# A change to a kernel

A Trainium2 kernel in raw Bass. Each change is traced through the code before it is run; then its result is given, and at the end why.

## The inputs

From the reference program:

~~~python
D_MODEL = 1024
BATCH = 1
SEQ = 256
DEPTH = 2
CTX_LEN = 256
GRID_W = 64
N_EVEN = (DEPTH + 1) // 2
N_ODD = DEPTH // 2
A_GROUPS = 4
A_GROUP_DIM = 128
A_WIDTH = A_GROUPS * A_GROUP_DIM
A_CHUNK = 128
B_HEADS = 4
B_HEAD_DIM = 128
B_WIDTH = B_HEADS * B_HEAD_DIM
B_CONV = 3
GDN_CHUNK = 64
AB_SPLITS = (A_WIDTH, 2 * A_WIDTH, 2 * A_WIDTH + 3 * B_WIDTH, 2 * A_WIDTH + 4 * B_WIDTH,
             2 * A_WIDTH + 4 * B_WIDTH + 2 * B_HEADS)
AB_IN = 2 * A_WIDTH + 4 * B_WIDTH + 4 * B_HEADS
AB_MIX = A_WIDTH + B_WIDTH
C_HEADS = 8
C_NOPE = 128
C_ROPE = 64
C_VDIM = 128
C_Q_LORA = 384
C_KV_LORA = 256
C_IN = C_Q_LORA + C_KV_LORA + C_ROPE
Q_BLOCK = 128
ROPE_THETA = 10000.0
D_FF = 2816
FFN_CONV = 3
EPS = 1e-6
DEPTH_2 = 1
HEAD_DIM = 64
MIX_WIDTH = D_MODEL
N_HEADS_A = (MIX_WIDTH // 2) // HEAD_DIM
N_HEADS_B = (MIX_WIDTH // 2) // HEAD_DIM
D_NOPE = HEAD_DIM
D_ROPE = HEAD_DIM // 2
KV_RANK = 2 * HEAD_DIM
V_DIM = HEAD_DIM
IDX_HEADS = 8
IDX_DIM = HEAD_DIM
TOPK_MAX = 256
def setup_inputs(seed=0):
    out = dict(first_inputs(seed))
    for name, value in second_inputs(seed + 1).items():
        if name != "x":
            out[name + "_2"] = value
    return out
def setup_inputs(seed=0):
    import zlib
    import numpy as np
    out = dict(_drawn_inputs(seed))
    spreads = {}
    factors = {'a_ln_g': 5.429,
     'a_ln_b': 7.828,
     'b_norm_g': 3.759,
     'mla_q_norm_g': 8.0,
     'mla_kv_norm_g': 4.925,
     'kv_norm_g_2': 8.0,
     'norm_cross_g_2': 8.0,
     'norm_mem_g_2': 8.0,
     'norm_mlp_g_2': 9.67,
     'norm_final_g_2': 7.434}
    for name, (base, spread) in spreads.items():
        noise = np.random.default_rng([zlib.crc32(name.encode()), seed]).standard_normal(out[name].shape)
        drawn = base * np.exp(spread * noise) if base else spread * noise
        out[name] = __import__('jax').numpy.asarray(drawn.astype(out[name].dtype))
    for name, factor in factors.items():
        out[name] = (out[name] * factor).astype(out[name].dtype)
    return out
~~~

## The kernel

This version passes the check below. Parts that the changes do not touch are left out, as marked.

~~~python
import math
from contextlib import ExitStack
import concourse.bass as bass
from concourse import mybir
P = 128
D = 1024
KC = D // P
SEQ = 256
T2 = 2 * SEQ
D_FF = 2816
FC = D_FF // P
D_FF_2 = 4096
# ... lines 13 to 44 left out
B0, T0 = {}, {}
_b = _t = 0
for _name, _nb, _nt in STAGES:
    B0[_name], T0[_name] = _b, _t
# ... lines 49 to 51 left out
NORMS = [("n1_0", 8, T2), ("n2_0", 8, T2), ("n1_1", 8, T2), ("cq", 3, SEQ), ("ckv", 2, T2), ("mem", 8, SEQ), ("n2_1", 8, SEQ), ("mix", 8, SEQ),
         ("final1", 8, SEQ), ("kv2", 1, SEQ), ("cross", 8, SEQ), ("mlp", 8, SEQ), ("final2", 8, SEQ)]
NORM_I = {n: i for i, (n, _, _) in enumerate(NORMS)}
SPLIT = {"n1_0", "n2_0", "n1_1", "cq", "ckv", "n2_1", "mix", "cross", "mem", "mlp"}
MODULATED = {"n1_0": (0, 0), "n2_0": (0, 3), "n1_1": (1, 0), "n2_1": (1, 3)}
SUMMED = ("n2_0", "n1_1", "n2_1", "mix", "final1", "cross", "mlp", "final2")
EARLY = KC - 2
# ... lines 59 to 64 left out
for _name, _nc, _ in NORMS:
# ... lines 66 to 82 left out
def tables():
# ... lines 84 to 89 left out
    for d in range(2):
        for s in (1, 2, 4, 8, 16, 32):
            pair = (jh // (2 * s)) == (ih // (2 * s))
            lo, hi = (jh // s) % 2, (ih // s) % 2
# ... lines 94 to 120 left out
def lay_out(a):
# ... lines 122 to 131 left out
    def blocks(w, pad=0):
        b = tiles(w, pad)
        m, _, k, _ = b.shape
# ... lines 135 to 158 left out
    uq = a["mla_w_uq"][0].reshape(384, 8, 192)
# ... lines 160 to 173 left out
    assert [len(s) for s in stream] == [n for _, n, _ in STAGES]
# ... lines 175 to 202 left out
DONE_BLOCK, DONE_TILE = {}, {}
# ... lines 204 to 220 left out
        elif name in ("in2_v", "xv"):
# ... lines 222 to 232 left out
def two_blocks_kernel(nc, x_in, mem_in, a_head, a_stream, cond_rows, w_stream, cols, gdn_tables, late_tables, ident, ws_t, bs_row, ln_rows, w_uk, w_uv, out):
# ... lines 234 to 237 left out
    with ctx:
        base = -(-nc.sbuf_base // 64) * 64
        end = nc.sbuf_usable_end // 32 * 32
        cursor = [base]
        def place(name, shape, dt=F32):
            size = 4
            for s in shape[1:]:
                size *= s
            size = -(-size // 32) * 32
            t = nc.alloc_sbuf_tensor_at(name, shape, dt, offset=cursor[0])
            cursor[0] += size
            assert cursor[0] <= end, (name, cursor[0] - end)
            return t
# ... lines 251 to 267 left out
        HH = place("h_high", [P, KC, T2], F32R)
        HL = place("h_low", [P, KC, T2], F32R)
        zone = cursor[0]
        cursor[0] = tmp_at
# ... lines 272 to 274 left out
        cursor[0] = after_tmp
        SQN = place("squares_n1_1", [P, KC, T2])
        cursor[0] = tmp_at + 4 * T2 * 4
        CB1 = place("cond_rows1", [P, 2, D])
        cursor[0] = tmp_at
# ... lines 280 to 283 left out
        cursor[0] = tmp_at
# ... lines 285 to 291 left out
        cursor[0] = decay_at
        VN = place("v_new", [P, 2, HEADS, P])
        SD = place("state_decayed", [P, 2, HEADS, P])
        cursor[0] = decay_at
        ONQ = place("out_squares", [P, HEADS, SEQ])
        cursor[0] = decay_at
        LNR = place("ln_rows_sb", [P, 2, 4, P])
        cursor[0] = zone
# ... lines 300 to 314 left out
        cursor[0] = inverse_at
# ... lines 316 to 318 left out
        cursor[0] = uv_at
        ACOL = place("a_cols", [P, COL_RING, 2, BLOCK])
        cursor[0] = zone + FRONT * T2 * 4
        WHF = place("w_high_front", [P, 2, BLOCK], F32R)
        WLF = place("w_low_front", [P, 2, BLOCK], F32R)
        assert cursor[0] <= uv_at
        cursor[0] = zone
        CW = place("cond_wide", [P, KC, P])
        MR = place("mod_rows", [2, 4, 256])
        assert cursor[0] <= zone + FRONT * T2 * 4
        cursor[0] = inverse_at
# ... lines 330 to 332 left out
        squares_at = cursor[0]
# ... lines 334 to 338 left out
        cursor[0] = squares_at
        SQK = place("k_squares", [P, 4, T2])
        cursor[0] = after_tmp
# ... lines 342 to 345 left out
        cursor[0] = zone
        AH0 = place("act_high0", [P, FC, T2], F32R)
        AL0 = place("act_low0", [P, FC, T2], F32R)
        PROD1 = place("mod_products1", [P, D])
# ... lines 350 to 365 stand in the diff
        cursor[0] = late
        PJ = place("proj", [P, 22, SEQ])
        VBK = place("dil_v", [P, 2, 512])
        CTK = place("c_tok", [P, 2, P])
# ... lines 370 to 382 left out
        cursor[0] = late
        QC = place("cross_q", [P, 8, SEQ])
        cursor[0] = late
        AH2 = place("act_high2", [P, 32, SEQ], F32R)
        AL2 = place("act_low2", [P, 32, SEQ], F32R)
        late_end = end - 2 * BLOCK * 4
        cursor[0] = a_ring_at
        WH2 = place("w_high2", [P, 2, BLOCK], F32R)
        cursor[0] = late_end
        WL2 = place("w_low2", [P, 2, BLOCK], F32R)
        cursor[0] = tmp_at
# ... lines 394 to 403 left out
        def lead(name):
            return 2 if B0[name] < B0["in1"] else 3
# ... lines 406 to 413 left out
        PLS = ctx.enter_context(nc.psum_tensor("proj", [P, 2, 512], F32))
        BKS = ctx.enter_context(nc.psum_tensor("bank", [P, 6, 512], F32))
        PL = [PLS[:, i, :] for i in range(2)]
        BK = [BKS[:, i, :] for i in range(6)]
        SHIFTS = (BK[1], BK[5])
        def first_bank(t):
            return BK[t] if 2 <= t < FRONT else PL[t % 2]
        ROWS = [(BK[0], BK[1]), (PL[0], PL[1])]
        SUMS = [BK[i] for i in (0, 2, 3, 4)]
        OUT_BANKS = (PL, BK[0:2])
# ... lines 424 to 429 left out
        def ltab(name, j=0, w=SEQ):
            return LTAB[:, LATE_AT[name] + j * w:LATE_AT[name] + (j + 1) * w]
        def sem(name):
            return ctx.enter_context(nc.semaphore(name))
# ... lines 434 to 439 stand in the diff
        cond_spread, shifted, shift_rows, shift_turned, mod_front, sq_added = map(
            sem, ("cond_spread", "shifted", "shift_rows", "shift_turned", "mod_front", "sq_added"))
        m_front = sem("m_front")
        w_landed = [sem(f"w_landed{i}") for i in range(4)]
        a_landed = [sem(f"a_landed{i}") for i in range(2)]
        w_high, w_low, pe_done, tile_out = map(sem, ("w_high_ready", "w_low_ready", "pe_done", "tile_out"))
        cond_ready, mod_ready, init, m_acc = map(sem, ("cond_ready", "mod_ready", "init", "m_acc"))
        rows_in = sem("rows_in")
        n_sq, n_early, n_ss, n_root, n_std, n_bc, n_xn, n_hi, n_lo = map(sem, ("n_sq", "n_early", "n_ss", "n_root", "n_std", "n_bc", "n_xn", "n_hi", "n_lo"))
        conv_mid, conv_done, silu_done, act_done, act_hi, act_lo = map(sem, ("conv_mid", "conv_done", "silu_done", "act_done", "act_hi", "act_lo"))
        dve_step, act_step = sem("dve_step"), sem("act_step")
# ... lines 451 to 453 left out
        G = {n: sem(n) for n in names}
        sc_w, sc_v, sc_s, sc_state, sc_o, sc_out, sc_sd = ([sem(f"{n}{d}") for d in range(2)] for n in (
            "scan_w", "scan_v", "scan_s", "scan_state", "scan_o", "scan_out", "scan_sd"))
        names = ("rp_m rp_d at_s at_m at_p at_n at_t at_pt at_o at_hi at_y ol_out ol_o ix_l ix_r ix_a km_zero km_done we_t we_ready ct_t ct_out "
                 "ql_m ql_out").split()
        A = {n: sem(n) for n in names}
        class Layer:
            def __init__(self, name, heads, key_tiles, per_group, a0, e0, scale):
                self.name, self.heads, self.kt, self.per, self.a0, self.e0 = name, heads, key_tiles, per_group, a0, e0
                self.n, self.scale = 2 * heads, scale
                self.banks = [BK[0], BK[1], PL[0]] if name == "cross" else [BK[0], BK[1], PL[0], PL[1]]
# ... lines 465 to 471 left out
                self.pairs = [(0, 4), (1, 5), (2, 6), (3, 7)] if name == "dsa" else [(0, 2), (1, 3), (4, 6), (5, 7)]
        MLA = Layer("mla", 8, 4, 4, 0, 0, 192 ** -0.5)
        DIL = PairLayer("dil", 16, 4, 64 ** -0.5)
        DSA = PairLayer("dsa", 24, 6, 96 ** -0.5)
# ... lines 476 to 482 stand in the diff
        MIX_ROWS = TMP[:, 0, CTX]
        ROPE2_TILES = [*range(QI, QI + 4), KI, QR, QR + 1, KRP, *range(QB, QB + 4), *range(KB, KB + 4)]
        ROPE2 = [(PJ[:, i, :], T0["in2"] + i, "32" if i in (QR, QR + 1, KRP) else "64") for i in ROPE2_TILES]
        SIDE = 16
# ... lines 487 to 489 left out
        def rope_at(m):
            return [i for i, tile_ in enumerate(ROPE2_TILES) if tile_ == m - 2]
# ... lines 492 to 524 left out
        HALVES = (slice(0, 64), slice(64, P))
# ... lines 526 to 543 left out
        def _(pe):
# ... lines 545 to 551 left out
            def free_bank(t, off=0):
                pe.wait_ge(tile_out, (t - 1 if FRONT <= t < FRONT + 2 else t + 1) + off)
# ... lines 554 to 578 left out
            def norm_sum(name, c=0, count=1):
                _, nch, width = NORMS[NORM_I[name]]
                chunks = [0, *range(EARLY, nch)] if name in SUMMED else range(nch)
# ... lines 582 to 590 left out
            def norm_spread(name):
                pe.wait_ge(n_std, NORM_I[name] + 1)
                for t in range(NORMS[NORM_I[name]][2] // P):
                    last = mm(BK[0][:, t * P:(t + 1) * P], STD[:, 8 + t:9 + t].to_broadcast([P, P]), ID[:], start=True, stop=True)
                last.then_inc(n_bc, 1)
            def norm(name):
                norm_sum(name)
                norm_spread(name)
# ... lines 599 to 915 left out
            for j in range(2):
                out_part(j, range(6, KC), LAT, KC - 1).then_inc(pe_done, 1)
# ... lines 918 to 980 left out
            def chunks(name, per, xh, xl, ready, beside=None):
                done = -1
                for m in range(dict((s, n) for s, _, n in STAGES)[name]):
                    t = T0[name] + m
                    free_bank(t)
                    for k in range(per):
                        n, w = B0[name] + (m * per + k) // 8, slice((m * per + k) % 8 * P, ((m * per + k) % 8 + 1) * P)
                        if n != done:
                            weights(n)
                            done = n
                        if m == 0:
                            pe.wait_ge(n_lo, NORM_S0[ready] + k + 1)
                        last = mm3(PL[t % 2][:, 0:xh.shape[2]], wh(n)[:, w], wl(n)[:, w], xh[:, k, :], xl[:, k, :], k == 0, k == per - 1)
                    last.then_inc(pe_done, 1)
                    if beside:
                        beside(m)
            def moving(name, xh, xl, x0, some, toks, per_tile):
                for b in some:
                    n = B0[name] + b
                    weights(n)
                    first, final = b % per_tile == 0, b % per_tile == per_tile - 1
                    for tok in range(toks):
                        t = T0[name] + (b // per_tile) * toks + tok
                        if first:
                            free_bank(t)
                        for kk in range(2):
                            k = 2 * (b % per_tile) + kk
                            x = slice(x0 + tok * P, x0 + (tok + 1) * P)
                            w = slice(kk * 512, (kk + 1) * 512)
                            o = PL[t % 2][:]
                            mm(o, xh[:, k, x], wh(n)[:, w], start=(first and kk == 0), stop=False)
# ... lines 1012 to 1018 stand in the diff
                for i in some:
                    x, t, which = tiles[i]
                    pe.wait_ge(tile_out, t + 3)
                    if i >= 2:
                        pe.wait_ge(A["rp_d"], r0 + i - 1)
                    mm(rope_bank(r0, i)[:, 0:SEQ], ltab("perm32" if which == "32" else "perm64", 0, P), x, start=True, stop=True).then_inc(A["rp_m"], 1)
            pe.wait_ge(late_in, 16)
            for b in range(2):
# ... lines 1027 to 1033 stand in the diff
                for a in range(ly.n + 3):
                    if a < ly.n:
                        if ly is MLA and a % 2 == 0:
                            if a >= nb:
                                pe.wait_ge(A["at_p"], a - nb + 2)
                            scores(a, ly.banks[a % nb:a % nb + 2])
                        elif ly is not MLA:
                            pe.wait_ge(A["at_p"], ly.a0 + max(0, a - nb + 1))
                            scores(a // 2, a % 2, ly.banks[a % nb]).then_inc(A["at_s"], 1)
# ... lines 1043 to 1048 left out
                    if a >= 3:
# ... lines 1050 to 1054 left out
                        h, qt = (p // 4 * 2 + p % 2, p // 2 % 2) if ly is MLA else (p // 2, p % 2)
                        values(h, qt, PT[:, p % 2, :, :]).then_inc(A["at_o"], 1)
            def pair_step(ly, a, scores, values):
                if a < ly.n:
# ... lines 1059 to 1061 left out
                    last.then_inc(A["at_s"], 1)
# ... lines 1063 to 1071 left out
                if 3 <= a < ly.n + 3:
# ... lines 1073 to 1080 left out
                    elif p == 0:
                        pe.wait_ge(A["at_y"], DIL.e0)
                    for i in range(2):
                        last = values(ly.pairs[e][i], p % 2, PT[:, p % 2, i * nk:(i + 1) * nk, :], nk)
                    last.then_inc(A["at_o"], 1)
# ... lines 1086 to 1095 stand in the diff
                    last = mm(BK[4 + h // 2 % 2][:, at:at + P], VT[:, k, h * P:(h + 1) * P], pt[:, k, :], start=(k == 0), stop=(k == 3))
                return last
            attend(MLA, mla_scores, mla_values)
            project("out1", LAT, SEQ, lambda k: (A["at_y"], k // 2 + 1))
            norm("n2_1")
            up(1, LAT, SEQ)
            down(1, AH1, AL1, SEQ)
            def dil_scores(h, qt, o):
                q, po = slice(qt * P, (qt + 1) * P), 64 * (h % 2)
                return mm(o, PJ[po:po + 64, QB + h // 2, q], PJ[po:po + 64, KB + h // 2, 0:(1 + qt) * P], start=True, stop=True)
            def dil_values(h, qt, pt, nk):
                po, at = 64 * (h % 2), h // 2 % 2 * SEQ + qt * P
# ... lines 1108 to 1110 left out
            r1 = len(ROPE1)
            def index_logits(b):
                for c in index_at(b):
                    qt, h = c // 8, c % 8
# ... lines 1115 to 1117 left out
                    mm(index_bank(c)[:, 0:w], PJ[po:po + 64, QI + h // 2, qt * P:(qt + 1) * P], PJ[po:po + 64, KI, 0:w], start=True, stop=True).then_inc(A["ix_l"], 1)
# ... lines 1119 to 1133 left out
            pe.wait_ge(A["rp_d"], r1 + len(ROPE2))
# ... lines 1135 to 1149 left out
            for j in range(SIDE):
                if j < 8:
                    if j == 0:
                        pe.wait_ge(n_lo, NORM_S0["mem"] + KC)
# ... lines 1154 to 1165 left out
                if j == DIL_AT:
# ... lines 1167 to 1170 left out
                    pe.wait_ge(tile_out, T0["xk"] + 2)
                if j >= DIL_AT:
                    pair_step(DIL, j - DIL_AT, dil_scores, dil_values)
            pe.wait_ge(tile_out, T0["out2"] + 2)
# ... lines 1175 to 1216 left out
            pe.wait_ge(tile_out, T0["xo"] + 2)
# ... lines 1218 to 1248 left out
        def _(sp):
# ... lines 1250 to 1322 left out
            for k in range(0, KC, 4):
                sp.wait_ge(n_xn, NORM_X0["final2"] + k + 4)
                sp.dma_start(out[:, k:k + 4, :], X[:, k:k + 4, LAT]).then_inc(out_done, 16)
            sp.wait_ge(out_done, 32)
        @block.gpsimd
        def _(pool):
# ... lines 1329 to 1447 left out
        def _(act):
# ... lines 1449 to 1461 left out
            def done(t, off=0):
                act.wait_ge(pe_done, DONE_TILE[t] + off)
# ... lines 1464 to 1481 left out
            def norm_high(name, some=None):
                width = NORMS[NORM_I[name]][2]
                if name not in SPLIT:
                    return
                parts = norm_parts(name)
                for i in some or range(len(parts)):
                    k, own = parts[i]
                    act.wait_ge(n_xn, NORM_X0[name] + i + 1)
                    if name in MODULATED:
                        layer, part = MODULATED[name]
                        act.wait_ge(*((mod_front, k // 2 + 1) if name == "n1_0" else (mod_ready, 1 if name == "n2_0" else 2)))
                        for x, s in own:
                            last = f(norm_dst(name, k, 0)[:, x], TMP[:, k, x], ACT.Identity, bias=MOD[:, layer, part, k, s:s + 1])
                        last.then_inc(n_hi, 1)
                    else:
                        f(norm_dst(name, k, 0), TMP[:, k, 0:width], ACT.Copy).then_inc(n_hi, 1)
# ... lines 1498 to 1500 left out
            def norm(name, ready):
                norm_start(name)
                for k in range(NORMS[NORM_I[name]][1]):
                    square(name, k, ready(k))
                norm_end(name)
# ... lines 1506 to 1529 left out
            def conv_in(t, k, cv, taps, width, it=0, per=0):
# ... lines 1531 to 1534 left out
                f(C1[:, k % 2, 0:width], first_bank(t)[:, 0:width], ACT.Identity, scale=C[:, ds(taps + 3 * k + 1 + 3 * per * it, 1)]).then_inc(tile_out, 1)
# ... lines 1536 to 1541 left out
            def copy_shift(g):
                act.wait_ge(shifted, g + 1)
                f(MR[0:2, g, :], SHIFTS[g % 2][0:2, 0:256], ACT.Copy).then_inc(shift_rows, 1)
# ... lines 1545 to 1547 left out
            for j in range(2):
                f(SM[:, j:j + 1], col("one"), ACT.Copy).then_inc(tile_out, 1)
# ... lines 1550 to 1577 left out
            def gate_rows():
# ... lines 1579 to 1582 left out
                f(SM[:, 2:3], col("one"), ACT.Copy).then_inc(tile_out, 1)
# ... lines 1584 to 1594 left out
            for t in range(GATES, 25):
# ... lines 1596 to 1604 left out
                elif t < GATE_AT:
                    done(t)
                    f(UV[:, t - UV_AT, :], PL[t % 2][:], ACT.Gelu).then_inc(tile_out, 1)
                else:
                    done(t)
                    f(GATE[:, t - GATE_AT, :], PL[t % 2][:], ACT.Silu).then_inc(tile_out, 1)
# ... lines 1611 to 1621 left out
            def spatial_gate(k):
                if 13 <= k < 17:
                    for t in (k - 13,):
                        act.wait_ge(G["vt_t"], t + 1)
                        f(UV[:, 4:8, t * P:(t + 1) * P], PL[t % 2][:].rearrange("p (a b) -> p a b", a=4), ACT.Copy, accum_out=SM[:, 50 + t:51 + t]).then_inc(G["vt_out"], 1)
# ... lines 1627 to 1651 left out
            for st in range(2):
                for q in range(4 if st else 0):
                    prelim_exp(1, q)
                for k in range(4, NSTEP):
# ... lines 1656 to 1659 left out
                    f(M1[x, k % 2, :, :], BK[k % 2][x, 0:4 * 64].rearrange("p (h j) -> p h j", h=HEADS), ACT.Copy).then_inc(G["lv_m1"], 1)
# ... lines 1661 to 1670 left out
                for q in range(4):
                    act.wait_ge(G["uw_ready"], 4 * st + q + 1)
                    f(UU[:, q, :, :], bank(2 + 2 * (q % 2), 4, P), ACT.Copy).then_inc(G["u_out"], 1)
# ... lines 1674 to 1683 left out
            for t in range(4):
                act.wait_ge(G["sp_y"], t + 1)
                f(HH[:, 0:4, t * P:(t + 1) * P], UV[:, 0:4, t * P:(t + 1) * P], ACT.Copy).then_inc(G["sp_hi"], 1)
            act.wait_ge(G["on_y"], 2)
            f(HH[:, 4:8, CTX], QKV[:, 8:12, CTX], ACT.Copy).then_inc(G["on_hi"], 1)
# ... lines 1689 to 1692 left out
            for p in range(2):
                act.wait_ge(G["on_y"], 3 + p)
                f(HH[:, 4 + 2 * p:6 + 2 * p, LAT], QKV[:, 8 + 2 * p:10 + 2 * p, LAT], ACT.Copy).then_inc(G["on_hi"], 1)
            residuals("out0", 1, "n2_0")
            def up(layer, ah, width):
# ... lines 1698 to 1707 left out
                def high(p, i):
                    act.wait_ge(act_done, FC * layer + p + 1 + 2 * i)
                    f(ahf[:, ds(p * width + 2 * width * i, width)], A32[:, 0:width], ACT.Copy).then_inc(act_hi, 1)
# ... lines 1711 to 1739 left out
            def copy_to(name, flat, width):
                def evac(s, i):
                    done(T0[name] + s, 4 * i)
                    f(flat[:, ds(s * width + 4 * width * i, width)], PL[(T0[name] + s) % 2][:, 0:width], ACT.Copy).then_inc(tile_out, 1)
# ... lines 1744 to 1746 left out
            norm_high("n1_1", range(KC, KC + 3))
            for m, o in enumerate([CQ[:, 0, :], CQ[:, 1, :], CQ[:, 2, :], CKV[:, 0, :], CKV[:, 1, :], KR[:]]):
                split(B0["in1"] + m + lead("in1"))
                if m == 2:
                    norm_high("n1_1", range(KC + 4, 2 * KC))
                done(T0["in1"] + m)
                f(o, PL[(T0["in1"] + m) % 2][:, 0:o.shape[1]], ACT.Copy).then_inc(tile_out, 1)
                if m == 0:
                    norm_high("n1_1", range(KC + 3, KC + 4))
                if m == 2:
                    norm_start("cq")
                    for k in range(3):
                        square("cq", k, (tile_out, T0["in1"] + k + 3))
                if m == 3:
                    norm_root("cq")
                if m == 4:
                    norm_high("cq")
                    norm_start("ckv")
# ... lines 1765 to 1782 stand in the diff
                if j == 6:
# ... lines 1784 to 1793 stand in the diff
                    if 2 <= a < ly.n + 2:
                        p = a - 2
                        act.wait_ge(A["at_t"], ly.a0 + p + 1)
                        if ly.a0 + p >= 2:
                            act.wait_ge(A["at_o"], ly.a0 + p - 1)
                        f(PT[:, p % 2, 0:ly.kt, :], BK[2 + p % 2][:, 0:w].rearrange("p (k q) -> p k q", k=ly.kt), ACT.Copy).then_inc(A["at_pt"], 1)
                    if a < ly.n:
# ... lines 1801 to 1804 left out
                        f(PB[:, r, 0:w], ly.banks[a % len(ly.banks)][:, 0:w], ACT.Exp, scale=STD[:, 10 + a % 2:11 + a % 2] if ly is CRS else ly.scale, bias=SM[:, 20 + r:21 + r], accum_out=SM[:, 24 + r:25 + r]).then_inc(A["at_p"], 1)
                    if a >= ly.lag and (a - ly.lag) % ly.per == 0:
                        e = (a - ly.lag) // ly.per
                        act.wait_ge(A["at_o"], ly.a0 + ly.per * (e + 1))
                        f(out_chunks(HH, e), out_bank(e), ACT.Copy).then_inc(A["at_hi"], 1)
            def pair_step(ly, a, out_bank, out_chunk):
                if 2 <= a < ly.n + 2:
# ... lines 1812 to 1815 left out
                    f(PT[:, p % 2, 0:2 * nk, :], BK[2 + p % 2][:, 0:2 * nk * P].rearrange("p (k q) -> p k q", k=2 * nk), ACT.Copy).then_inc(A["at_pt"], 1)
# ... lines 1817 to 1823 left out
                if ly is DSA and a >= 5 and a % 2 == 1 and (a - 5) // 2 < 4:
# ... lines 1825 to 1828 left out
                    f(OL[:, e % 2, :, :], BK[4 + e % 2][:, 0:T2].rearrange("p (i q) -> p i q", i=2), ACT.Copy).then_inc(A["ol_out"], 1)
                if a >= ly.lag and (a - ly.lag) % ly.per == 0:
# ... lines 1831 to 1835 left out
                    f(out_chunk(HH, e), out_bank(e), ACT.Copy).then_inc(A["at_hi"], 1)
# ... lines 1837 to 1840 left out
            for m in range(22):
                split(B0["in2"] + m + lead("in2"))
                if m not in UNTURNED:
                    done(T0["in2"] + m)
                    if m - 1 in UNTURNED:
                        act.wait_ge(tile_out, T0["in2"] + m + 2)
                    f(PJ[:, m, :], PL[(T0["in2"] + m) % 2][:, 0:SEQ], ACT.Copy).then_inc(tile_out, 1)
# ... lines 1848 to 1855 left out
                if m == 2:
                    act.wait_ge(n_bc, NORM_I["mix"] + 2)
                    f(MIX_ROWS, BK[0][:, CTX], ACT.Copy).then_inc(mix_rows, 1)
# ... lines 1859 to 1867 left out
            for b in range(4):
# ... lines 1869 to 1871 left out
                if b == 3:
                    for m in range(2):
                        t = T0["in2_v"] + m
                        done(t)
                        f(VBK[:, m, :], PL[t % 2][:], ACT.Identity, scale=STD[:, 10 + m:11 + m]).then_inc(tile_out, 1)
                    act.wait_ge(A["ct_t"], 1)
                    f(CTK[:], BK[5][:, 0:SEQ].rearrange("p (k c) -> p k c", k=2), ACT.Copy).then_inc(A["ct_out"], 1)
                index_relu(b)
            for j in range(SIDE):
                if j < 8:
                    split(B0["xk"] + j + lead("xk"))
                    done(T0["xk"] + j)
                    f(KCR[:, j, :], PL[(T0["xk"] + j) % 2][:, 0:SEQ], ACT.Copy).then_inc(tile_out, 1)
                else:
                    split(B0["xv"] + j - 8 + lead("xv"))
                    if j % 4 == 3:
                        for m in (2 * (j // 12), 2 * (j // 12) + 1):
                            t = T0["xv"] + m
                            done(t)
                            f(VC[:, m % 2, m // 2 * 512:(m // 2 + 1) * 512], PL[t % 2][:], ACT.Copy).then_inc(tile_out, 1)
                index_relu(4 + j)
                if j < 4:
                    for h in (2 * j, 2 * j + 1):
                        act.wait_ge(A["ql_m"], h + 1)
                        f(QL[:, h, :], latent_bank(h)[:, 0:SEQ], ACT.Copy).then_inc(A["ql_out"], 1)
# ... lines 1897 to 1901 left out
            for s in range(8):
                split(B0["xq"] + s + lead("xq"))
                done(T0["xq"] + s)
                f(QC[:, s, :], PL[(T0["xq"] + s) % 2][:, 0:SEQ], ACT.Copy).then_inc(tile_out, 1)
# ... lines 1906 to 1910 left out
            def up2_tile(s, i):
# ... lines 1912 to 1915 left out
                f(C1[:, s % 2, 0:SEQ], PL[t % 2][:, 0:SEQ], ACT.Relu).then_inc(tile_out, 1)
                act.wait_ge(tile_out, t + 3 + 4 * i)
# ... lines 1918 to 1927 left out
        def _(dve):
# ... lines 1929 to 1934 left out
            def low(n, off=0):
                if n >= NBLK:
                    return
                dve.wait_ge(w_high, n + 1 + off)
                v.tensor_tensor(wl(n), RAW[:, n % 4, :], wh(n), ALU.subtract).then_inc(w_low, 1)
# ... lines 1940 to 1953 left out
            def norm(name, beside=None):
                i = NORM_I[name]
                width = NORMS[i][2]
                parts = norm_parts(name)
                norm_factor(name)
                dve.wait_ge(n_bc, i if name == "final2" else i + 1)
                layer, part = MODULATED.get(name, (0, 0))
                def low_part(j):
                    k, own = parts[j]
                    dve.wait_ge(n_hi, NORM_S0[name] + j + 1)
                    if name in MODULATED:
                        for x, s in own:
                            last = v.scalar_tensor_tensor(norm_dst(name, k, 1)[:, x], TMP[:, k, x], MOD[:, layer, part, k, s:s + 1], norm_dst(name, k, 0)[:, x],
                                                          ALU.add, ALU.subtract)
                    else:
                        last = v.tensor_tensor(norm_dst(name, k, 1), TMP[:, k, 0:width], norm_dst(name, k, 0), ALU.subtract)
                    last.then_inc(n_lo, 1)
                for j, (k, own) in enumerate(parts):
                    src = norm_src(name, k)
                    o = TMP[:, k, 0:width] if name in SPLIT else src
                    if name in MODULATED:
                        for x, s in own:
                            ins = v.scalar_tensor_tensor(o[:, x], src[:, x], GM[:, layer, part // 3, k, s:s + 1], BK[0][:, x], ALU.mult, ALU.mult)
                    else:
                        gain = {"cq": "mla_q", "ckv": "mla_kv"}.get(name, name)
                        ins = v.scalar_tensor_tensor(o, src, col(gain, k), BK[0][:, 0:width], ALU.mult, ALU.mult)
                    ins.then_inc(n_xn, 1)
                    if name in SPLIT and j:
                        low_part(j - 1)
                    if beside:
                        beside(j)
                if name in SPLIT:
                    low_part(len(parts) - 1)
# ... lines 1987 to 1997 left out
            def conv(t, k, cv, taps, width, it=0, per=0):
                n = width // SEQ
                o = C1[:, k % 2, 0:width].rearrange("p (s t) -> p s t", s=n)
                dve.wait_ge(tile_out, t + 3 + per * it)
# ... lines 2002 to 2004 left out
            def add(name, m, gate, width, it=0, per=0):
                t = T0[name] + m
                blocks = DONE_TILE[T0[name] + 1] - DONE_TILE[T0[name]]
                dve.wait_ge(pe_done, DONE_TILE[t] + blocks * per * it)
# ... lines 2009 to 2016 left out
                last.then_inc(tile_out, 1)
# ... lines 2018 to 2117 left out
            for t in range(GATES, 24):
# ... lines 2119 to 2137 left out
                if t == 16:
# ... lines 2139 to 2150 left out
                    v.tensor_tensor(BR, by_k, by_q, ALU.subtract).then_inc(G["g_cum"], 1)
# ... lines 2152 to 2208 left out
            for st in range(2):
# ... lines 2210 to 2251 left out
                for k in range(2):
                    n = 2 * st + k
                    if n:
                        for d in range(2):
                            q = 2 * chunk_tile(k, d) + d
                            dve.wait_ge(sc_w[d], n)
                            v.tensor_tensor(VN[:, d, :, :], UU[:, q, :, :], bank(d, 4, P), ALU.subtract).then_inc(sc_v[d], 1)
# ... lines 2259 to 2274 left out
            v.tensor_tensor(HL[:, 4:8, CTX], QKV[:, 8:12, CTX], HH[:, 4:8, CTX], ALU.subtract).then_inc(G["y_b"], 1)
            out_factor(1)
            out_norm(1)
            for p in range(2):
                dve.wait_ge(G["on_hi"], 2 + p)
                v.tensor_tensor(HL[:, 4 + 2 * p:6 + 2 * p, LAT], QKV[:, 8 + 2 * p:10 + 2 * p, LAT], HH[:, 4 + 2 * p:6 + 2 * p, LAT], ALU.subtract).then_inc(G["y_b"], 1)
# ... lines 2281 to 2286 left out
            def up(layer, ah, al, width):
# ... lines 2288 to 2298 left out
                def low_part(p, i):
                    dve.wait_ge(act_hi, FC * layer + p + 1 + 2 * i)
                    o = ds(p * width + 2 * width * i, width)
                    v.tensor_tensor(alf[:, o], A32[:, 0:width], ahf[:, o], ALU.subtract).then_inc(act_lo, 1)
# ... lines 2303 to 2335 left out
            def down(layer, width):
                name = f"dn{layer}"
                if layer == 0:
                    for m in range(KC):
# ... lines 2340 to 2351 left out
                        low(B0[name] + 3 * m + 2 + lead(name))
# ... lines 2353 to 2355 left out
                for m in range(KC + 1):
                    if m < KC:
                        for k in range(3):
                            low(B0[name] + 3 * m + k + lead(name))
                    if m:
                        dve.wait_ge(n_hi, NORM_S0["mix"] + m)
                        v.scalar_tensor_tensor(norm_dst("mix", m - 1, 1), X[:, m - 1, LAT], MIX_GAIN[:, m - 1:m], norm_dst("mix", m - 1, 0), ALU.mult, ALU.subtract).then_inc(n_lo, 1)
                    if m < KC:
                        add(name, m, 11, width)
            def rest(name, first=0, last=None):
                for b in range(first, last or next(n for s, n, _ in STAGES if s == name)):
                    low(B0[name] + b + lead(name))
            project("out0", T2, 2)
            norm("n2_0")
            up(0, AH0, AL0, T2)
            dve.wait_ge(m_acc, 2 + 2 * (MOD_IN + MOD_UP))
            link(modulation(A_FIRST + MOD_IN, MOD_UP))
            down(0, T2)
            dve.wait_ge(mod_ready, 2)
            norm("n1_1", lambda j: low(B0["in1"] + 2 + (j > KC)) if j in (KC, KC + 4) else None)
# ... lines 2376 to 2385 stand in the diff
                    cos, sin = ("cm", "sm") if which == "m" else ("c" + which, "s" + which)
                    dve.wait_ge(A["rp_m"], r0 + i + 1)
                    v.tensor_tensor(RT[:, i % 2, :], rope_bank(r0, i)[:, 0:SEQ], ltab(sin), ALU.mult)
                    link(v.tensor_tensor(x, x, ltab(cos), ALU.mult))
# ... lines 2390 to 2396 stand in the diff
                    w = ly.kt * P
                    if a < ly.n:
                        r = a % 3
                        dve.wait_ge(A["at_s"], ly.a0 + a + 1)
                        link(v.tensor_reduce(SM[:, 16 + r:17 + r], ly.banks[a % len(ly.banks)][:, 0:w], AXES.X, ALU.max))
# ... lines 2402 to 2411 left out
                    if a >= ly.lag and (a - ly.lag) % ly.per == 0:
                        e = (a - ly.lag) // ly.per
                        dve.wait_ge(A["at_hi"], ly.e0 + e + 1)
                        v.tensor_tensor(out_chunks(HL, e), out_bank(e), out_chunks(HH, e), ALU.subtract).then_inc(A["at_y"], 1)
            def pair_step(ly, a, out_bank, out_chunk, mask):
                if a < ly.n:
                    r, w = a % 3, (1 + a % 2) * P
                    sx = SX[:, a % 2, :, 0:w]
                    dve.wait_ge(A["at_s"], ly.a0 + a + 1)
# ... lines 2421 to 2430 left out
                if a >= ly.lag and (a - ly.lag) % ly.per == 0:
                    e = (a - ly.lag) // ly.per
                    dve.wait_ge(A["at_hi"], ly.e0 + e + 1)
                    v.tensor_tensor(out_chunk(HL, e), out_bank(e), out_chunk(HH, e), ALU.subtract).then_inc(A["at_y"], 1)
# ... lines 2435 to 2442 left out
            for m in range(22):
# ... lines 2444 to 2453 left out
                if m in UNTURNED:
                    dve.wait_ge(pe_done, DONE_TILE[T0["in2"] + m])
                    dve.wait_ge(tile_out, T0["in2"] + m + 2)
                    v.tensor_tensor(PJ[:, m, :], PL[(T0["in2"] + m) % 2][:, 0:SEQ], MIX_ROWS, ALU.mult).then_inc(tile_out, 1)
# ... lines 2458 to 2460 left out
                for k in range(4 * (m - 20), 4 * (m - 20) + 4):
                    x = X[:, k, LAT]
                    v.scalar_tensor_tensor(x, x, col("final1", k), BK[0][:, LAT], ALU.mult, ALU.mult).then_inc(n_xn, 1)
            def index_sum(b):
                for c in index_at(b):
                    qt, h = c // 8, c % 8
# ... lines 2467 to 2509 left out
            def unscaled(name, then):
                for m in range(KC + 1):
# ... lines 2512 to 2514 left out
                    if m:
                        dve.wait_ge(n_hi, NORM_S0[then] + m)
                        v.scalar_tensor_tensor(norm_dst(then, m - 1, 1), X[:, m - 1, LAT], col(then, m - 1), norm_dst(then, m - 1, 0), ALU.mult, ALU.subtract).then_inc(n_lo, 1)
# ... lines 2518 to 2528 left out
            def up2_tile(s, i):
                low(B0["up2"] + s + lead("up2"), 4 * i)
                dve.wait_ge(tile_out, T0["up2"] + s + 3 + 4 * i)
# ... lines 2532 to 2536 left out
                v.tensor_tensor(alf[:, o], square, ahf[:, o], ALU.subtract).then_inc(act_lo, 1)
# ... lines 2538 to 2548 left out
            def add_scaled(m, i=0):
                t = T0["dn2"] + m
                dve.wait_ge(pe_done, DONE_TILE[t] + 8 * i)
                dve.wait_ge(dn_scaled, m + 1 + 2 * i)
                v.tensor_tensor(TMP[:, 6, CTX], PL[t % 2][:, CTX], TMP[:, 5, CTX], ALU.mult).then_inc(dn_scaled, 1)
                dve.wait_ge(dn_scaled, m + 2 + 2 * i)
                o = XF[:, ds(m * T2 + SEQ + 2 * T2 * i, SEQ)]
                v.tensor_tensor(o, o, TMP[:, 6, CTX], ALU.add).then_inc(tile_out, 1)
# ... lines 2557 to 2578 left out
~~~

## The check

Each version is built for the chip and then run in the instruction-level simulator with its race detector on. The run must end, and the outputs must be finite and agree with the reference within bounds. A version can fail by a data race, a semaphore race, a deadlock, NaN or inf, wrong values, a read of memory that it has not written, or a refusal by the build. The simulator fills memory that was never written with NaN and refuses most reads of bytes that still belong to an earlier tile.

## Change 1, to the kernel above

~~~diff
--- before.py
+++ after.py
@@ -350,16 +350,25 @@
         cursor[0] = zone
         LTAB = place("late_tab", [P, NLATE])
         late = cursor[0]
+        KR = place("kr", [P, T2])
+        MQ = place("mla_q", [P, 4, SEQ])
+        MRH = place("mla_rope_high", [P, 4, SEQ], F32R)
+        MRL = place("mla_rope_low", [P, 4, SEQ], F32R)
+        KNH = place("mla_k_high", [P, 8, T2], F32R)
+        VT = place("mla_v", [P, 4, 1024])
+        CKH = place("ckv_high", [P, 2, T2], F32R)
+        CKL = place("ckv_low", [P, 2, T2], F32R)
+        cq_at = cursor[0]
         CQ = place("cq", [P, 3, SEQ])
         CKV = place("ckv", [P, 2, T2])
-        KR = place("kr", [P, T2])
-        MQ = place("mla_q", [P, 12, SEQ])
-        KN = place("mla_k", [P, 8, T2])
-        VT = place("mla_v", [P, 4, 1024])
         CQH = place("cq_high", [P, 3, SEQ], F32R)
         CQL = place("cq_low", [P, 3, SEQ], F32R)
-        CKH = place("ckv_high", [P, 2, T2], F32R)
-        CKL = place("ckv_low", [P, 2, T2], F32R)
+        after_cq = cursor[0]
+        cursor[0] = cq_at
+        KNL = place("mla_k_low", [P, 8, T2], F32R)
+        assert cursor[0] >= after_cq
+        KRH = place("kr_high", [P, T2], F32R)
+        KRL = place("kr_low", [P, T2], F32R)
         cursor[0] = late
         AH1 = place("act_high1", [P, FC, SEQ], F32R)
         AL1 = place("act_low1", [P, FC, SEQ], F32R)
@@ -434,6 +443,7 @@
         cols_in, x_ready, gdn_in, ws_in, late_in, uk_in, mem_ready, out_done = map(
             sem, ("cols_in", "x_ready", "gdn_in", "ws_in", "late_in", "uk_in", "mem_ready", "out_done"))
         dn_scaled = sem("dn_scaled")
+        qk_high, rope_high, rope_low = sem("qk_high"), sem("rope_high"), sem("rope_low")
         mix_gain, mix_rows = sem("mix_gain"), sem("mix_rows")
         a_cols = [sem(f"a_cols{i}") for i in range(COL_RING)]
         a_rows = [sem(f"a_rows{i}") for i in range(ROW_RING)]
@@ -476,7 +486,9 @@
         CRS = Layer("cross", 4, 2, 2, 32, 8, 256 ** -0.5)
         LAT = slice(SEQ, T2)
         CTX = slice(0, SEQ)
-        ROPE1 = [(MQ[:, 8 + i, :], T0["uq"] + 8 + i, "m") for i in range(4)] + [(KR[:, LAT], T0["in1"] + 5, "m")]
+        ROPE1 = [(KR[:, LAT], T0["in1"] + 5, "m")] + [(MQ[:, i, :], T0["uq"] + 8 + i, "m") for i in range(4)]
+        ROPE1_PARTS = [(KR[:], KRH[:], KRL[:])] + [(MQ[:, i, :], MRH[:, i, :], MRL[:, i, :]) for i in range(4)]
+        assert cursor[0] <= end
         QI, KI, WI, LAT_KV, QR, KRP, QB, KB, QN = 0, 4, 5, 6, 7, 9, 10, 14, 18
         UNTURNED = (WI, LAT_KV, *range(QN, QN + 4))
         MIX_GAIN = SM[:, 64:72]
@@ -1012,7 +1024,7 @@
                             mm(o, xh[:, k, x], wl(n)[:, w], start=False, stop=False)
                             last = mm(o, xl[:, k, x], wh(n)[:, w], start=False, stop=(final and kk == 1))
                         last.then_inc(pe_done, 1)
-            chunks("uq", 3, CQH, CQL, "cq", lambda m: norm_spread("ckv") if m == 2 else None)
+            chunks("uq", 3, CQH, CQL, "cq", lambda m: norm_spread("ckv") if m == 4 else None)
             norm("mem")
             chunks("ukv_k", 2, CKH, CKL, "ckv")
             def rotate(tiles, r0, some):
@@ -1027,7 +1039,6 @@
                 rotate(ROPE1, 0, (2 * b, 2 * b + 1))
                 moving("ukv_v", CKH, CKL, 0, (b,), 4, 1)
             rotate(ROPE1, 0, (4,))
-            pe.wait_ge(A["rp_d"], len(ROPE1))
             pe.wait_ge(tile_out, T0["out1"] + 2)
             def attend(ly, scores, values):
                 nb = len(ly.banks)
@@ -1086,10 +1097,16 @@
             def mla_scores(a, banks):
                 h, qt = a // 4 * 2, a // 2 % 2
                 q = slice(qt * P, (qt + 1) * P)
-                for i, o in enumerate(banks):
-                    mm(o[:], MQ[:, h + i, q], KN[:, h + i, :], start=True, stop=False)
-                for i, o in enumerate(banks):
-                    mm(o[:], MQ[HALVES[i], 8 + h // 2, q], KR[HALVES[i], :], start=False, stop=True).then_inc(A["at_s"], 1)
+                nope = [(h_, k_) for h_, k_ in ((HH, KNH), (HH, KNL), (HL, KNH))]
+                for j, (qx, kx) in enumerate(nope):
+                    for i, o in enumerate(banks):
+                        mm(o[:], qx[:, h + i, SEQ + qt * P:SEQ + (qt + 1) * P], kx[:, h + i, :], start=(j == 0), stop=False)
+                pe.wait_ge(rope_low, 2 + h // 2)
+                for j, (qx, kx) in enumerate(((MRH, KRH), (MRH, KRL), (MRL, KRH))):
+                    for i, o in enumerate(banks):
+                        last = mm(o[:], qx[HALVES[i], h // 2, q], kx[HALVES[i], :], start=False, stop=(j == 2))
+                        if j == 2:
+                            last.then_inc(A["at_s"], 1)
             def mla_values(h, qt, pt):
                 at = h % 2 * SEQ + qt * P
                 for k in range(4):
@@ -1765,18 +1782,27 @@
                     for k in range(2):
                         square("ckv", k, (tile_out, T0["in1"] + k + 6))
             norm_root("ckv")
-            def walk(name, place_of, beside=None):
+            def walk(name, place_of, beside=None, high=None, first=False):
                 nb, nt = next((b, t) for s, b, t in STAGES if s == name)
                 events = [(DONE_BLOCK[B0[name] + b], 0, b) for b in range(nb)] + [(DONE_TILE[T0[name] + t], 1, t) for t in range(nt)]
                 for _, is_tile, j in sorted(events):
                     if is_tile:
-                        o = place_of(j)
-                        done(T0[name] + j)
-                        f(o, PL[(T0[name] + j) % 2][:, 0:o.shape[1]], ACT.Copy).then_inc(tile_out, 1)
+                        o, t = place_of(j), T0[name] + j
+                        done(t)
+                        if high and j < 8:
+                            f(o, PL[t % 2][:, 0:o.shape[1]], ACT.Copy).then_inc(qk_high, 1)
+                        else:
+                            if j == first:
+                                act.wait_ge(tile_out, t + 2)
+                            f(o, PL[t % 2][:, 0:o.shape[1]], ACT.Copy).then_inc(tile_out, 1)
                         if beside:
                             beside(j)
                     else:
                         split(B0[name] + j + lead(name))
+            def rope_parts(*some):
+                for i in some:
+                    act.wait_ge(A["rp_d"], i + 1)
+                    f(ROPE1_PARTS[i][1], ROPE1_PARTS[i][0], ACT.Copy).then_inc(rope_high, 1)
             def beside_uq(j):
                 if j == 4:
                     norm_high("ckv")
@@ -1784,10 +1810,11 @@
                     norm_start("mem")
                     for k in range(KC):
                         square("mem", k, (mem_ready, 16))
-            walk("uq", lambda m: MQ[:, m, :], beside_uq)
+            walk("uq", lambda m: HH[:, m, LAT] if m < 8 else MQ[:, m - 8, :], beside_uq, True, 8)
             norm_root("mem")
-            walk("ukv_k", lambda m: KN[:, m, :], lambda m: norm_high("mem", (m,)))
-            walk("ukv_v", lambda m: VT[:, m % 4, m // 4 * 512:(m // 4 + 1) * 512])
+            walk("ukv_k", lambda m: KNH[:, m, :], lambda m: norm_high("mem", (m,)), True)
+            walk("ukv_v", lambda m: VT[:, m % 4, m // 4 * 512:(m // 4 + 1) * 512],
+                 lambda m: rope_parts(*{1: (0,), 3: (1,), 5: (2,), 6: (3,), 7: (4,)}.get(m, ())), first=0)
             def attend(ly, out_bank, out_chunks):
                 for a in range(ly.steps):
                     w = ly.kt * P
@@ -2376,10 +2403,25 @@
             rest("in1", 1, 4)
             norm("cq")
             rest("in1", 4)
-            norm("ckv")
-            rest("uq")
-            norm("mem")
-            rest("ukv_k")
+            def qk_low(name, m):
+                t = T0[name] + m
+                hi, lo = (HH[:, m, LAT], HL[:, m, LAT]) if name == "uq" else (KNH[:, m, :], KNL[:, m, :])
+                dve.wait_ge(qk_high, m + 1 + (8 if name == "ukv_k" else 0))
+                v.tensor_tensor(lo, PL[t % 2][:, 0:hi.shape[1]], hi, ALU.subtract).then_inc(tile_out, 1)
+            events = [(DONE_BLOCK[B0["uq"] + b], 0, b) for b in range(5)] + [(DONE_TILE[T0["uq"] + t], 1, t) for t in range(8)]
+            for _, is_tile, j in sorted(events):
+                if not is_tile:
+                    low(B0["uq"] + j + lead("uq"))
+                elif j not in (4, 5):
+                    qk_low("uq", j)
+                if is_tile and j == 3:
+                    norm("ckv", lambda k: qk_low("uq", 4 + k))
+            def beside_mem(m):
+                qk_low("ukv_k", m)
+                if m == 3:
+                    low(B0["ukv_k"] + lead("ukv_k"))
+            norm("mem", beside_mem)
+            low(B0["ukv_k"] + 1 + lead("ukv_k"))
             def rotate(tiles, r0, some):
                 for i in some:
                     x, _, which = tiles[i]
@@ -2390,7 +2432,19 @@
                     v.tensor_tensor(x, x, RT[:, i % 2, :], ALU.add).then_inc(A["rp_d"], 1)
             dve.wait_ge(late_in, 16)
             dve.wait_ge(n_lo, NORM_S0["mem"] + KC)
-            rotate(ROPE1, 0, range(len(ROPE1)))
+            def rope_parts(*some):
+                for i in some:
+                    x, hi, lo = ROPE1_PARTS[i]
+                    dve.wait_ge(rope_high, i + 1)
+                    v.tensor_tensor(lo, x, hi, ALU.subtract).then_inc(rope_low, 1)
+            rotate(ROPE1, 0, range(2))
+            rope_parts(0)
+            rotate(ROPE1, 0, (2,))
+            rope_parts(1)
+            rotate(ROPE1, 0, (3,))
+            rope_parts(2)
+            rotate(ROPE1, 0, (4,))
+            rope_parts(3, 4)
             rest("ukv_v")
             def attend(ly, out_bank, out_chunks):
                 for a in range(ly.steps):
~~~

### Trace

1. Inventory, in diff order.
   - Layout at `late`: `MQ` shrinks to 4 tiles and `KN` becomes `KNH`/`KNL`. `MRH`, `MRL`, `KRH`, `KRL` are new. `KNL` aliases `CQ`, `CKV`, `CQH`, `CQL`.
   - New semaphores `qk_high`, `rope_high`, `rope_low`.
   - `ROPE1` puts `KR` first; `ROPE1_PARTS` is new.
   - PE: the ckv spread moves from m 2 to m 4, the `rp_d` wait before attention goes, and scores become split products.
   - ScalarE: `walk` gains `high`/`first`; `rope_parts` is new.
   - VectorE: `qk_low` is interleaved with lows and norms; rotations are interleaved with `rope_parts`.

2. Space. `KR` 2048, `MQ`/`MRH`/`MRL` 3 × 4096, `KNH` 16384, `VT` 16384, `CKH`/`CKL` 8192 put `cq_at` at late + 55296. `KNL` adds 16384 and `KRH`/`KRL` add 4096, ending at late + 75776 against 68608 before. The overlay is 3072 + 4096 + 3072 + 3072 = 13312, below 16384, so its assert holds. `AH0`, `AL0`, `PROD1` already take 45056 × 2 + 4096 = 94208 from `zone`, so the new end stays within `end` while the table stays within 18432 bytes; staying below `WL2` at `late_end` is not shown by this. `NLATE` is in left-out lines; the rotations' six 256-wide tables plus two 128-wide permutations alone need 7168.

3. Does `KNL` overwrite live bytes? `KNL[:, 0]` covers `CQ`; m 1 to 6 reach `CKV`, `CQH`, `CQL`. The write in `qk_low("ukv_k", m)` follows `dve.wait_ge(qk_high, m + 9)`, and that increment follows `done` on a ukv_k tile. PE matmuls complete in program order, so the uq reads of `CQH`/`CQL` are over. `CKV` is last read by `norm("ckv")` on VectorE, whose `n_xn` ScalarE waits for in `norm_high("ckv")`, ahead of the `qk_high` that VectorE waits for here, and by ScalarE squares that precede its root. The overlay is ordered.

4. q in `HH[:, m, LAT]`/`HL`. These held n1_1, read by in1 matmuls. ScalarE writes after uq tile m is done, later than all of in1 on PE. `HL` is written after `qk_high`. Attention output later overwrites `HH` LAT: `act.wait_ge(A["at_o"], ly.a0 + ly.per * (e + 1))` with per 4 covers both heads and both query tiles of pair e, whose scores precede those values on PE. `HL` follows `at_hi`. The body of `out_chunks` is left out; `(A["at_y"], k // 2 + 1)` agrees with chunks 2e and 2e+1.

5. Can `tile_out` be met by unordered increments? In uq, tiles 0 to 7 increment from VectorE and 8 to 11 from ScalarE. At j 8, `if j == first: act.wait_ge(tile_out, t + 2)` waits for tile 7, since tile t finished means t + 3. VectorE's uq 0 needs `qk_high` 1, issued after in1's last ScalarE increment. ukv_k 0 needs `qk_high` 9, after uq 11. ukv_v passes `first=0`. The default `first=False` equals 0, but ukv_k sends all 8 tiles through the `high` branch. One ordered chain results.

6. Banks. ScalarE reads `PL[t % 2]`, then VectorE reads it after `qk_high`, and only VectorE's increment releases it to `free_bank`. ScalarE's next tile is in the other bank. `qk_low` has one PSUM input and one SBUF input, which is legal; outputs are 4-byte SBUF.

7. Deadlock in uq? With three chunks per tile, blocks 0 to 4 close at tiles 2, 5, 7, 10, 11. VectorE runs t0, t1, b0, t2, t3, then `norm("ckv", ...)`. PE tile 4 needs tile 2 released, then spreads. VectorE makes part 0 and runs `qk_low` 4, needing `qk_high` 5; ScalarE gave that before its `norm_high("ckv")`. Part 1 and `low_part(0)` follow. `qk_low` 5 needs ScalarE through split b1 and tile 5; PE tile 5 needs tile 3 released and uq block 2, whose low came from in1's `rest`. It moves. Then `low_part(1)`, b1, t6, b2, t7, b3, b4; tiles 10 and 11 are released by ScalarE alone.

8. ukv_k beside the mem norm. j 0: `n_xn`, then `qk_low` 0 needs `qk_high` 9; PE runs tile 0 after the mem spread with ckv lows done. j 1: `low_part(0)` needs `norm_high("mem", (0,))`, which ScalarE runs right after tile 0. j 3: the low of ukv_v+1 follows split b0, placed before tile 3. j 7: `qk_low` 7, then `low_part(7)` after the loop, then b1's low. The two streams advance step for step. A slice such as `(0,)` is a non-empty tuple, so `some or range` does not widen it.

9. Rotations. PE turns 0 and 1, ukv_v tiles 0 to 3, 2 and 3, tiles 4 to 7, then 4. ScalarE splits part 0 after tile 1, part 1 after 3, part 2 after 5, part 3 after 6, part 4 after 7. VectorE runs r0, r1, p0, r2, p1, r3, p2, r4, p3, p4. p2 needs `rope_high` 3 after tile 5, whose ScalarE waits want `rp_d` 1 to 3, already given. r4 needs PE past tile 7, which needs tile 5 evacuated; ScalarE after tile 6 needs `rp_d` 4, given by r3 before p2. No cycle forms.

10. What replaces the removed `pe.wait_ge(A["rp_d"], len(ROPE1))`? Operands: h 0 waits `rope_low` 2, which covers `KR` and the first rope tile; h 6 waits 5, covering all. VectorE counts `rope_low` only after `rope_high`, so `MRH`/`KRH` are ordered too. `KNL`, `HL` and `VT` come under `tile_out` at `T0["out1"] + 2`.

11. Does that removal expose a bank? Early scores write `BK[0]`, `BK[1]`, `PL[0]`, `PL[1]`. `PL` is covered by `tile_out`. The mem norm's `BK[0]` reads precede rotation 0, and PE has seen `rp_d` 3 before `rotate(ROPE1, 0, (4,))`. Rotations 3 and 4 may still be unread when the first nope product starts. The body of `rope_bank` is left out; only banks 0 or 1 would collide. Banks 2 to 5 first receive transposes and values that follow VectorE's softmax, behind all rotations in its queue. Left open, with no printed line showing a collision.

12. Score arithmetic. Three nope products start with j 0 only; three rope products stop at j 2, and both banks increment `at_s` there, two per call as before. The slice `SEQ + qt * P` matches LAT; `HALVES[i]` with tile h // 2 matches head h + i. The two row halves go to different banks, so the row-tile collision rule of the Trainium skill's PSUM page is not touched. High and low parts drop only low × low, which is small.

13. Weighing. Waits, counts, aliases and indices close. The riskiest new access is the `KNL` overlay, closed by the `qk_high` wait in `qk_low`. The remaining doubt is the unseen `rope_bank`, then unseen tenants above late + 68608. The forecast is a pass.

Verdict before the run: it passes the check (chance of passing: 80 in 100).

### Result

The version passed the check. It also gave the right result on a Trainium2 chip.

## Why change 1 passed

A near version deadlocked:

~~~text
DeadlockException: Deadlock detected!
simulate(): machine quiescent with 57 timeline(s) still parked — deadlock:
  core 0 I-12663: parked on SemWait { wait: SyncWait { sync_type: semaphore, id: 109, ant_name: Some("qk_high"), wait_mode: sem_ge_imm, wait_value: Some(4), wait_reg: None }, receive_overhead_ns: 7 }
  core 0 I-14247: parked on SemWait { wait: SyncWait { sync_type: semaphore, id: 136, ant_name: Some("w_low_ready"), wait_mode: sem_ge_reg, wait_value: None, wait_reg: Some("SP_tmp_8249") }, receive_overhead_ns: 0 }
[cut]
~~~

From that version to this one:

~~~diff
--- before.py
+++ after.py
@@ -1025,5 +1025,5 @@
                             last = mm(o, xl[:, k, x], wh(n)[:, w], start=False, stop=(final and kk == 1))
                         last.then_inc(pe_done, 1)
-            chunks("uq", 3, CQH, CQL, "cq", lambda m: norm_spread("ckv") if m == 2 else None)
+            chunks("uq", 3, CQH, CQL, "cq", lambda m: norm_spread("ckv") if m == 4 else None)
             norm("mem")
             chunks("ukv_k", 2, CKH, CKL, "ckv")
~~~

The riskiest spot is where PE spreads the ckv norm while VectorE interleaves `qk_low` with that norm. VectorE calls `norm("ckv", ...)` only after `qk_low("uq", 3)`, which waits on `qk_high` 4. ScalarE gives that after PE finishes uq tile 3.

In the near version PE called `norm_spread("ckv")` at `m == 2`, before tile 3. There `pe.wait_ge(n_std, NORM_I[name] + 1)` waits for a value that likely comes from `norm_factor`, inside VectorE's `norm`; its body is left out. So PE waited on VectorE, VectorE on ScalarE, and ScalarE on PE tile 3. The message fits: I-12663 is parked on `qk_high` 4, and 4 is `m + 1` for uq tile 3 alone. I-14247, on `w_low_ready`, is likely a knock-on.

With `if m == 4` PE does tiles 3 and 4 first. Tile 4's `free_bank` needs only tile 2 released, so `qk_low` 3 passes, the norm starts, and `qk_low` 4 finds `qk_high` 5. There is an upper limit too: tile 6 needs tile 4 released, which `qk_low` does after the spread, so `m == 6` would close a cycle (not run). The rule, that a wait must not stand ahead of work its producer needs on the same in-order queue, comes from the code and the message.

The trace in hindsight. The forecast was right. Step 7 decided it: it walked the uq tiles with the spread after tile 4, though it did not say why an earlier spread fails.

Step 11 is false: "Rotations 3 and 4 may still be unread". Only rotation 4 may be: `tile_out` at `T0["out1"] + 2` needs ukv_v tile 7, and ScalarE waits for `rp_d` 4 before copying that tile, as step 9 noted.

Step 3 is false: "`KNL[:, 0]` covers `CQ`". It covers 2048 of its 3072 bytes.

The left-out `rope_bank`, the size of `NLATE` and the tenants above late + 68608 were open; the pass shows no collision or overflow there. Step 4 rested on the left-out `out_chunks`.

To carry over. When one engine's work is interleaved with a norm that another engine must spread, check that the spread stands after every tile the norm's start waits for, and before the first tile that needs a bank released after the spread.
